# A change to a kernel

A Trainium2 kernel in raw Bass. Each change is traced through the code before it is run; then its result is given, and at the end why.

## The inputs

From the reference program:

~~~python
D_MODEL = 1024
BATCH = 1
SEQ = 256
DEPTH = 2
HG_HEADS = 4
HG_DK = 128
HG_DV = 128
HG_WIDTH = HG_HEADS * HG_DV
HG_CHUNK = 64
DA_HEADS = 4
DA_HEAD_DIM = 64
DA_V_DIM = 2 * DA_HEAD_DIM
DA_WIDTH = DA_HEADS * DA_V_DIM
Q_BLOCK = 128
D_FF = 2816
N_EXPERTS = 8
TOP_K = 2
D_FF_EXPERT = 3584
N_DENSE = (DEPTH + 1) // 2
N_MOE = DEPTH // 2
ADA_CHUNKS = 6
EPS = 1e-6
IN_SIZES = (HG_HEADS * HG_DK, HG_HEADS * HG_DK, HG_WIDTH, HG_WIDTH,
            DA_HEADS * 2 * DA_HEAD_DIM, DA_HEADS * 2 * DA_HEAD_DIM, DA_WIDTH,
            D_MODEL, D_MODEL)
D_IN = sum(IN_SIZES)
MLA_HEADS = 8
MLA_NOPE_DIM = 64
MLA_ROPE_DIM = 32
MLA_V_DIM = 64
MLA_Q_RANK = 384
MLA_KV_RANK = 256
MLA_QK_DIM = MLA_NOPE_DIM + MLA_ROPE_DIM
MOBA_HEADS = 8
MOBA_HEAD_DIM = 64
MOBA_WIDTH = MOBA_HEADS * MOBA_HEAD_DIM
MOBA_BLOCK = 256
MOBA_TOPK = 3
MOBA_Q_CHUNK = 16
CONV_CH = 512
CONV_WIDTH = 31
FFN_CONV_WIDTH = 3
ATTN_Q_BLOCK = 128
ROPE_THETA = 10000.0
NORM_EPS = 1e-6
N_BRANCH = 3
def setup_inputs(seed=0):
    out = dict(first_inputs(seed))
    for name, value in second_inputs(seed + 1).items():
        if name != "x":
            out[name + "_2"] = value
    return out
def setup_inputs(seed=0):
    import zlib
    import numpy as np
    out = dict(_drawn_inputs(seed))
    spreads = {}
    factors = {'hgrn_norm_g': 4.047,
     'da_qnorm_g': 4.707,
     'da_knorm_g': 4.013,
     'da_subln_g': 4.055,
     'b_mod_2': 3.053,
     'mix_norm_g_2': 6.86,
     'mla_q_norm_g_2': 8.0,
     'mla_kv_norm_g_2': 8.0,
     'mla_qn_nope_g_2': 8.0,
     'mla_qn_rope_g_2': 8.0,
     'mla_kn_nope_g_2': 8.0,
     'mla_kn_rope_g_2': 8.0,
     'moba_qn_g_2': 8.0,
     'moba_kn_g_2': 8.0,
     'conv_dw_b_2': 8.0,
     'conv_ln_g_2': 8.0,
     'conv_ln_b_2': 8.0,
     'b_conv_pw2_2': 8.0,
     'ffn_norm_g_2': 3.091,
     'ffn_dw_b_2': 7.153}
    for name, (base, spread) in spreads.items():
        noise = np.random.default_rng([zlib.crc32(name.encode()), seed]).standard_normal(out[name].shape)
        drawn = base * np.exp(spread * noise) if base else spread * noise
        out[name] = __import__('jax').numpy.asarray(drawn.astype(out[name].dtype))
    for name, factor in factors.items():
        out[name] = (out[name] * factor).astype(out[name].dtype)
    return out
~~~

## The kernel

This version passes the check below. Parts that the changes do not touch are left out, as marked.

~~~python
from contextlib import ExitStack
import math
import numpy as np
import concourse.bass as bass
from concourse import mybir
ALU = mybir.AluOpType
ACT = mybir.ActivationFunctionType
F32 = mybir.dt.float32
I32 = mybir.dt.int32
AX = mybir.AxisListType
P = 128
T = 256
# ... lines 13 to 16 left out
FF_U = D_FF // 256
# ... lines 18 to 21 left out
EXPERT_CHUNKS = FE_U + DOWN_K
FE_S = FE_U // 2
PAIR_CHUNKS = 2 * EXPERT_CHUNKS
PAIRS = EXPERTS // 2
CONV_W = 31
RING = 4
SLOT = 4096
MODS = 3
EARLY_MODS = 24
ROUND_RING = 6
GBANKS = 3
NEG = -1.0e30
LEVELS = (1, 2, 4, 8, 16, 32, 64)
LAM_INIT = [0.8 - 0.6 * math.exp(-0.3 * l) for l in range(2)]
def column_map():
    at, n = {}, 0
    def put(name, width):
        nonlocal n
        at[name] = (n, width)
        n += width
    put("c1", 8)
    put("quarters", 1)
    put("c2", 8)
    for l in range(2):
        for name, width in (("mix_g", 8), ("ffn_g", 8), ("lb", 4), ("hg_g", 1), ("qn_g", 1), ("kn_g", 1), ("lam", 4),
                            ("sub_g", 1), ("mod_b", 48)):
            put(f"a{l}_{name}", width)
    put("router", 64)
    for l in range(2):
        for name, width in (("mix_g", 8), ("ffn_g", 8), ("mod_b", 48), ("ql_g", 3), ("kl_g", 2), ("qn_g", 1),
                            ("qr_g", 1), ("kn_g", 1), ("kr_g", 1), ("bq_g", 1), ("bk_g", 1), ("dw_w", 4 * CONV_W),
                            ("dw_b", 4), ("ln_g", 4), ("ln_b", 4), ("pw_b", 8), ("fw", 132), ("fb", 44)):
            put(f"b{l}_{name}", width)
    return at, n
def constant_map():
    at, n = {}, 0
    def put(name, width):
        nonlocal n
        at[name] = (n, width)
        n += width
    for name, width in (("ident", 128), ("ones", 256), ("blk64", 128), ("blk32", 128), ("rot64", 128),
                        ("rot32", 128), ("mask", 256), ("levels", 128 * len(LEVELS)), ("alibi", 4 * 256),
                        ("before", 64), ("earlier", 128), ("slots", 128), ("slots64", 128), ("width", 8), ("rank", 8), ("freq64", 1), ("freq32", 1)):
        put(name, width)
    return at, n
def constants():
    at, n = constant_map()
    c = np.zeros((P, n), np.float32)
    p, f = np.arange(P)[:, None], np.arange(P)[None, :]
    def put(name, value):
        o, w = at[name]
        c[:, o:o + w] = value
    put("ident", p == f)
    put("ones", 1.0)
    put("blk64", p // 64 == f // 64)
    put("blk32", p // 32 == f // 32)
    for w in (64, 32):
        h = w // 2
        same = p // w == f // w
        put(f"rot{w}", np.where(same & (p == f + h), -1.0, 0.0) + np.where(same & (p == f - h), 1.0, 0.0))
    dist = (P + p - np.arange(T)[None, :]).astype(np.float32)
    put("mask", np.where(dist < 0, NEG, 0.0))
    put("levels", np.concatenate([(p // (2 * s) == f // (2 * s)) & (p % (2 * s) < s) & (f % (2 * s) >= s)
                                  for s in LEVELS], 1))
    put("alibi", np.concatenate([np.where(dist < 0, NEG, -np.float32(8.0 * 2.0 ** (-8.0 * (h + 1) / 4)) * dist)
                                 for h in range(4)], 1))
    e, j = np.arange(8)[:, None], np.arange(8)[None, :]
    put("earlier", p < f)
    put("slots", np.arange(P, dtype=np.float32)[None, :])
    put("slots64", np.arange(P, dtype=np.float32)[None, :] % 64)
    put("rank", (np.arange(8) // 2 + 4 * (np.arange(8) % 2)).astype(np.float32)[None, :])
    put("width", np.where(np.arange(8) % 2, 64.0, np.where(np.arange(8), 96.0, 128.0)).astype(np.float32)[None, :])
    put("before", (j < e).astype(np.float32).reshape(1, 64))
    for name, w in (("freq64", 64), ("freq32", 32)):
        inv = (1.0 / (np.float32(10000.0) ** (np.arange(0, w, 2, dtype=np.float32) / np.float32(w)))).astype(np.float32)
        put(name, inv[np.arange(P) % (w // 2)][:, None])
    return c
LV = (0,) + LEVELS + (128,)
PHASES = ("n_sq", "n_sum", "n_fin", "n_turn", "n_rope", "h_prep", "h_span", "h_mul", "h_mm", "h_post", "h_out",
          "a_load", "a_soft", "a_weigh", "a_turn", "a_out", "a_copy", "lam_in", "lam_sum", "lam_out", "c_sub", "logits",
# ... lines 102 to 108 stand in the diff
    def chunk(name, idx, width):
        c = dict(id=(name,) + tuple(idx), n=state["chunk"], slot=state["chunk"] % RING, name=name, idx=idx, width=width)
        state["chunk"] += 1
        return c
    def unit(parts, rhs, evac, load, free, mode="F", tile=0, ready=(), after=()):
        u = dict(kind="unit", g=state["bank"], bank=state["bank"] % 2, parts=parts, rhs=rhs, evac=evac,
                 load=load, free=free, mode=mode, tile=tile, ready=ready, after=after)
        state["bank"] += 1
        return u
    def side(kind, **kw):
        s = {"kind": kind, "s": state["side"], "needs": [], **kw}
        state["side"] += 1
        return s
    def fence():
        state["fence"] += 1
        return dict(kind="fence", n=state["fence"])
    def adas(layer, lo, hi):
        out = []
        for a in range(lo, hi):
            out.append(dict(kind="ada", n=state["ada"], layer=layer, a=a))
            state["ada"] += 1
        return out
    def f_units(name, idx, kt, cols, rhs, evacs, ready=()):
        c = chunk(name, idx, kt * cols)
        n = len(evacs)
        return [unit([(c, kt, cols, 256 * j, 0)], rhs, evacs[j], [c] if j == 0 else [], [c] if j == n - 1 else [],
                     ready=ready) for j in range(n)]
    def t_units(c, kt, cols, col, rhs, evacs, load, ready=()):
        return [unit([(c, kt, cols, col, 0)], rhs, evacs[t], load if t == 0 else [], [c] if t == 1 else [], mode="T",
                     tile=t, ready=ready) for t in range(2)]
    def merge(units, sides, lead=0, every=1):
        out, i, n = [], 0, -1
        for u in units:
            out.append(u)
            n += u["kind"] == "unit"
            if u["kind"] == "unit" and n >= lead and (n - lead) % every == 0 and i < len(sides):
                out.append(sides[i])
                i += 1
        return out + sides[i:]
    def spread(items, extra):
        out, i, n = [], 0, 0
        units = sum(it["kind"] == "unit" for it in items)
        for it in items:
            out.append(it)
            if it["kind"] == "unit":
                n += 1
                while i * units < n * len(extra):
                    out.append(extra[i])
                    i += 1
        return out
    def between(items, extra):
        out, i = [], 0
        for n, it in enumerate(items):
            out.append(it)
            while i * len(items) < (n + 1) * len(extra) and i < len(extra):
                out.append(extra[i])
                i += 1
        return out
    def ph(kind, **kw):
        return dict(kind=kind, **kw)
    def small_norm(tag, src, nt, gain, inv, bank, tmp, total=False, mat="ones", const=1.0, post=None, need=(),
                   sum_after=(), y_after=(), col0=0, turn=None, turn_after=(), fin_after=()):
        return dict(tag=tag, src=src, nt=nt, gain=gain, inv=inv, bank=bank, room=tmp[0], sq=tmp[1], y=tmp[2], total=total, mat=mat,
                    const=const, post=post, need=list(need), sum_after=list(sum_after), y_after=list(y_after),
                    col0=col0, turn=turn, turn_after=list(turn_after), fin_after=list(fin_after))
    def lane(tag, what, v, Q, K, scale, bank, last, sm, tmp, need, vneed):
        return dict(tag=tag, what=what, v=v, Q=Q, K=K, scale=scale, bank=bank, last=last, sm=sm, tmp=tmp,
                    need=list(need), vneed=list(vneed), tiles=[(i, q) for i in range(4) for q in range(2)])
    def step(ln, k):
        pe = []
        if 0 <= k - 2 < 8:
            pe.append(ph("a_out", ln=ln, k=k - 2))
        if 0 <= k - 1 < 8:
            pe.append(ph("a_turn", ln=ln, k=k - 1))
        if k < 8:
            pe.append(ph("a_load", ln=ln, k=k))
        return pe
    def fin(ln, k):
        return [ph("a_soft", ln=ln, k=k), ] if k < 8 else []
    def give(ln, k):
# ... lines 189 to 191 left out
    def score(units, slots, tail=()):
        out = []
        for i, u in enumerate(units):
            out.append(u)
            out.extend(slots.get(i, []))
        assert all(i < len(units) for i in slots), sorted(slots)
# ... lines 198 to 203 left out
    def s_unit(S, parts, rhs, evac, load, free, pair=0):
        u = unit(parts, rhs, evac, load, free, mode="S")
        u.update(bank=(ff_bank(), ff_bank()), S=S, mix=state["mixed"], pair=pair, sums=u["g"] - pair, room=0, read=None)
# ... lines 207 to 211 left out
    def glu_units(S, name, pre, nu, evacs, halves):
        out = h_units(chunk(name, pre + (0,), SLOT), DK, "h", halves)
        for u in out:
            u["bank"] = ff_bank()
        out[1]["half_bank"] = out[0]["bank"]
        readers = []
        for i in range(1, nu):
            c = chunk(name, pre + (i,), SLOT)
            ea, eb = evacs(i)
            parts = [[(c, DK, 512, col, 0)] for col in (0, 256)]
            if i in UP_MIXED[S]:
                pair = [s_unit(S, parts[0], "h", ea, [c], [])]
                pair.append(s_unit(S, parts[1], "h", eb, [], [c], pair=1))
                n = UP_MIXED[S].index(i)
                for u in pair:
                    u.update(room=n % 2)
                if n >= 2:
                    pair[0]["read"] = readers[n - 2]
                readers.append(pair[1]["g"])
                if n == 0:
                    out.insert(-1, ph("t_mix", S=S, rhs="h"))
                out.insert(-1, ph("w_mix", unit=pair[0]))
                out += pair
            else:
                out.append(unit(parts[0], "h", ea, [c], []))
                out[-1]["bank"] = ff_bank()
                out.append(unit(parts[1], "h", eb, [], [c]))
                out[-1]["bank"] = ff_bank()
        return out
    def down_units(S, name, pre, kt, rhs, evacs, before, split):
        out, half = [], kt // 2
        for i in range(4):
            cs = [chunk(name, pre + (i, k), half * 256) for k in range(2)]
            parts = [(cs[0], half, 256, 0, 0), (cs[1], half, 256, 0, half)]
            if i in DOWN_MIXED[S]:
                out.append(s_unit(S, parts, rhs, evacs(i), cs, cs))
                if i > DOWN_MIXED[S][0]:
                    out[-1]["read"] = out[-2]["g"]
            elif i < 3 or not split:
                out.append(unit(parts, rhs, evacs(i), cs, cs))
                out[-1]["bank"] = ff_bank()
            else:
                out += [unit(parts, rhs, evacs(i), cs if u == 0 else [], cs if u == 1 else [], mode="H", tile=u)
                        for u in range(2)]
                for u in out[-2:]:
                    u["bank"] = ff_bank()
        out[0]["kready"] = {kt - 2 - 2 * i: ("hid", before - 2 * i) for i in range(4)}
        return out
    def mixes(S, downs, slots):
        for n, i in enumerate(DOWN_MIXED[S]):
            at = slots.setdefault(i - 1 if n else -1, [])
            at[0:0] = [ph("w_mix", unit=downs[i])] if n else [ph("t_mix", S=S, rhs="hid"), ph("w_mix", unit=downs[i])]
    def out_units(name, l, layer, last):
        c = chunk(name, (l, 0), SLOT)
        out = [unit([(c, DK, 512, 256 * j, 0)], "h", evac("resid", layer, 16, 2 * j), [c] if j == 0 else [],
                    [c] if j == 1 else []) for j in range(2)]
        out += h_units(chunk(name, (l, 1), SLOT), DK, "h", [evac("resid", layer, 16, 4)] * 2)
        out[0]["kready"] = {2 * u: ("y", last[u]["g"]) for u in range(4)}
        return out
    def leave(S, whole, split, cut, slots, at, layer, gain, shift, room):
        sq = lambda lo, hi, half, need: ph("x_sq", S=S, lo=lo, hi=hi, half=half, need=need, room=room)
        sums = lambda lo, hi, half: ph("x_sum", S=S, lo=lo, hi=hi, half=half, room=room)
        def rest(half):
            return [ph("x_fin", S=S, half=half, room=room), ph("x_mul", S=S, half=half, room=room, after=[]),
                    ph("x_aff", S=S, half=half, layer=layer, shift=shift)]
        if cut == 6:
            slots.setdefault(0, []).append(ph("tables"))
        early = [("evac", u["g"]) for u in whole]
        slots.setdefault(at, []).extend([ph("acol", S=S, layer=layer, gain=gain, scale=shift + 8),
                                         sq(0, cut, 0, early), sq(0, cut, 1, early)] +
                                        [ph("x_add", S=S, lo=0, hi=cut, half=half, room=room) for half in range(2)])
        slots.setdefault(at + 1, []).extend([sums(0, cut, 0), sums(0, cut, 1),
                                             sq(cut, 8, 0, [("evac", split[0]["g"])]),
                                             ph("x_add", S=S, lo=cut, hi=8, half=0, room=room)])
        split[1]["mid"] = {(12 if cut == 4 else 9): [sums(cut, 8, 0)]}
        read = rest(0)
        read[1]["after"] = [("unit", split[0]["g"])]
        slots[at + 1].extend(read)
        slots.setdefault(at + 2, []).extend([sq(cut, 8, 1, [("evac", split[1]["g"])]),
                                             ph("x_add", S=S, lo=cut, hi=8, half=1, room=room)])
        read = rest(1)
        read[1]["after"] = [("unit", split[1]["g"])]
        slots[at + 2].extend(read)
        return {(12 if cut == 4 else 9): [sums(cut, 8, 1)]}
    def enter(S, units, mid):
        for half in range(2):
            units[half]["kready"] = {k: ("h", S, half, k) for k in range(DK)}
        if mid:
            units[0]["mid"] = mid
    def whole_norm(S, layer, gain, shift, room, need):
        out = [ph("acol", S=S, layer=layer, gain=gain, scale=shift + 8)]
        out += [ph("x_sq", S=S, lo=0, hi=8, half=half, need=need, room=room) for half in range(2)] + [ph("tables")]
        for half in range(2):
            out += [ph("x_sum", S=S, lo=0, hi=8, half=half, room=room), ph("x_fin", S=S, half=half, room=room),
                    ph("x_mul", S=S, half=half, room=room, after=[]),
                    ph("x_aff", S=S, half=half, layer=layer, shift=shift)]
        return out
    plan.append(side("start", needs=[]))
    def first_mod(i):
        return dict(kind="first_mod", i=i, load=[chunk("first_mods", (i,), SLOT)])
    begin = whole_norm("a0m", 0, "a0_mix_g", 0, "a", [])
    pick = lambda kind: [it for it in begin if it["kind"] == kind]
    plan += [first_mod(0), first_mod(1)] + pick("x_sq") + pick("tables")
    plan += [ph("mod_cols", i=0)] + pick("x_sum") + [ph("mod_cols", i=1)]
    for half in range(2):
        plan += [pick("x_fin")[half], pick("x_mul")[half]]
    plan += [first_mod(2), first_mod(3), ph("mod_cols", i=2), ph("mod_cols", i=3)] + pick("acol") + pick("x_aff")
    mid = None
    for l in range(2):
        pre = f"a{l}"
        w, A = "w_in1", f"a{l}"
        z = h_units(chunk(w, (l, 1), SLOT), DK, "h", [evac("act", "Copy", "z", 0) for u in range(2)])
        enter(f"a{l}m", z, mid)
        dq = f_units(w, (l, 4), DK, 512, "h", [evac("act", "Copy", "dq", u) for u in range(2)])
        dk = f_units(w, (l, 5), DK, 512, "h", [evac("act", "Copy", "dk", u) for u in range(2)])
        q = f_units(w, (l, 0), DK, 512, "h", [evac("act", "Copy", "q", u) for u in range(2)])
        cd = chunk(w, (l, 6), SLOT)
        dv = t_units(cd, DK, 512, 0, "h", [evac("act", "Copy", "dv", u) for u in range(2)], [cd])
        cv = chunk(w, (l, 2), SLOT)
        v = t_units(cv, DK, 512, 0, "h", [evac("act", "Copy", "v", u) for u in range(2)], [cv])
        hg = f_units(w, (l, 3), DK, 512, "h", [evac("act", "Copy", "hg", u) for u in range(2)])
        gates = []
        for i in range(4):
            gates += f_units(w, (l, 7 + i), DK, 512, "h",
                             [evac("act", "Copy", "ga" if i < 2 else "gb", 2 * (i % 2) + u) for u in range(2)])
        gates[-1]["open"] = ("ga", "gb")
        gone = gates[-1]["g"]
        def landed(units):
            return [("evac", u["g"]) for u in units]
        n_z = small_norm(A + "z", "z", 4, f"{pre}_hg_g", 1.0 / 128, 0, ("hb", 0, 2048), post=("mul", "hg"),
                         need=[("h_out", A)] + landed(hg), sum_after=[("h_out", A)])
        n_dq = small_norm(A + "dq", "dq", 4, f"{pre}_qn_g", 1.0 / 64, 2, ("tmp", 0, 1024), mat="blk64",
                          need=landed(dq))
        n_dk = small_norm(A + "dk", "dk", 4, f"{pre}_kn_g", 1.0 / 64, 2, ("tmp", 0, 1024), mat="blk64",
                          need=landed(dk) + [("n_done", A + "dq")], sum_after=[("n_done", A + "dq")],
                          y_after=[("n_done", A + "dq")])
        ln = lane(A, "diff", "dv", "dq", "dk", 64 ** -0.5, 2, 4, 20, ("soft", 0),
                  [("n_done", A + "dq"), ("n_done", A + "dk")], landed(dv))
        n_do = small_norm(A + "do", "dq", 4, f"{pre}_sub_g", 1.0 / 128, 2, ("tmp", 0, 1024),
                          const=1.0 - LAM_INIT[l], need=[("a_copy", A, 7)],
                          sum_after=[("a_copy", A, 7)])
        pa = f_units("w_pa", (l,), 4, 1024, "z", [evac("gate", "ga", u, 0) for u in range(4)],
                     ready=[("n_done", A + "z")])
        pa[0]["after"] = [("gates_open", gone, "ga")]
        pb = f_units("w_pb", (l,), 4, 1024, "dq", [evac("gate", "gb", u, 1) for u in range(4)],
                     ready=[("n_done", A + "do")])
        pb[0]["after"] = [("gates_open", gone, "gb")]
        o = out_units("w_o1", l, l, pb)
        slots = {i: [] for i in range(34)}
        lam = dict(l=l, tag=A)
        slots[0] += [ph("lam_in", **lam)]
        slots[1] += [ph("h_prep", l=l, tag=A, need=landed(z))]
        if l == 0:
            slots[2] += [ph("consts")]
        slots[2] += [ph("lam_sum", **lam)]
        slots[3] += [ph("lam_out", **lam), ph("n_sq", nm=n_dq)]
        slots[4] += [ph("n_sum", nm=n_dq), ph("n_fin", nm=n_dq)]
        slots[5] += [ph("n_sq", nm=n_dk), ph("h_span", tag=A, i=1)]
        slots[6] += [ph("n_sum", nm=n_dk), ph("n_fin", nm=n_dk)]
        slots[7] += [ph("h_mul", tag=A, i=1, need=landed(q)), ph("h_span", tag=A, i=2)]
        for k in range(10):
            at = slots[8 + k]
            if k < 9:
                at += [ph("h_mm", tag=A, i=k, need=landed(q))]
            at += step(ln, k) + fin(ln, k)
            if k < 9:
                at += [ph("h_post", tag=A, i=k)]
            if 2 <= k + 1 < 9:
# ... lines 380 to 386 left out
        if l == 0:
            rest = adas(0, 16, 40)
            at = (3, 4, 4, 5, 6, 6, 7, 8, 10, 12, 14, 16) + tuple(range(18, 30))
# ... lines 390 to 392 left out
        for j, it in zip(at, rest):
            slots[j].append(it)
        assert len(at) == len(rest)
        mid = leave(f"a{l}f", o[:2], o[2:], 4, slots, 31, l, f"{pre}_ffn_g", 24, "a")
        if l == 0:
            plan.extend(score(z + dq + dk + q + dv + v + hg + gates + pa + pb + o, slots))
            items = glu_units("a0f", "f13", (), FF_U, lambda i: (evac("glu_a", i), evac("glu_b", i)),
                              [evac("glu_h")] * 2)
            enter("a0f", items, mid)
            last = items[-1]["g"]
            plan.extend(spread(items, adas(0, 40, 48) + adas(1, 0, 28)))
            downs = down_units("a0f", "f2", (), 22, "hid", lambda i: evac("resid", l, 40, 2 * i), last, True)
            slots = {0: adas(1, 28, 32), 1: adas(1, 32, 36)}
            mixes("a0f", downs, slots)
            mid = leave("a1m", downs[:3], downs[3:], 6, slots, 2, 1, "a1_mix_g", 0, "a")
            plan.extend(slots.pop(-1, []))
            plan.extend(score(downs, slots))
        else:
            slots[33] += [ph("logits")] + [items for n in sorted(mid) for items in mid[n]]
# ... lines 412 to 415 left out
            mid = None
    for l in range(2):
        pre, L = f"b{l}", 2 + l
        w, B = "w_in2", f"b{l}"
        def landed(units):
            return [("evac", u["g"]) for u in units]
        lat = h_units(chunk(w, (l, 0), SLOT), DK, "h", [evac("act", "Copy", "lat", 0) for u in range(2)])
        enter(f"b{l}m", lat, mid)
# ... lines 424 to 480 left out
        units = lat + ca + cg + mq + mk + mv + uq + kn + va + gates + m_out + pw + l_out + o
        slots = {i: [] for i in range(len(units))}
# ... lines 483 to 490 left out
        mv[0]["mid"] = {4: [ph("n_sum", nm=n_mk), ph("n_turn", nm=n_mq)]}
# ... lines 492 to 499 left out
        l_at = tuple(range(22, 32))
# ... lines 501 to 513 left out
        for j, it in zip((2, 3, 4, 5) + tuple(22 + 22 * j // (len(rest) - 4) for j in range(len(rest) - 4)), rest):
# ... lines 515 to 520 left out
        mid = leave(f"b{l}f", o[:2], o[2:], 4, slots, len(units) - 3, L, f"{pre}_ffn_g", 24, "b")
        plan.extend(score(units, slots))
        items = glu_units(f"b{l}f", "up", (l,), FF_U, lambda i: (evac("fir_a", l, i), evac("fir_b", l, i)),
                          [evac("fir_h", l, 0)] * 2)
        enter(f"b{l}f", items, mid)
        last = items[-1]["g"]
        plan.extend(spread(items, adas(3, 0, 16) if l == 0 else []))
# ... lines 528 to 532 left out
        if l == 0:
            mid = leave("b1m", downs[:3], downs[3:], 6, slots, 2, 3, "b1_mix_g", 0, "b")
        plan.extend(slots.pop(-1, []))
        plan.extend(score(downs, slots))
    plan.append(dict(kind="end", stores=[u["g"] for u in downs]))
    mixed = [it for it in plan if it["kind"] == "unit" and it["mode"] == "S"]
    for n, it in enumerate(mixed):
# ... lines 540 to 563 left out
    def now(self):
        return self.book.count.get(self.name, 0)
# ... lines 566 to 571 left out
    def now(self):
        return self.n * self.book.whole.get(self.name, 1) + self.book.count.get(self.name, 0)
# ... lines 574 to 603 left out
def build(nc, arrays, out, book, ccols, ccons):
# ... lines 605 to 608 left out
    with ExitStack() as ctx:
# ... lines 610 to 612 left out
        hT = sb("hT", [P, 8, T])
# ... lines 614 to 752 left out
        def turn_of(S):
            return ("a0m", "a0f", "a1m", "a1f", "b0m", "b0f", "b1m", "b1f").index(S)
# ... lines 755 to 795 left out
        vector_done, rows_loaded = sem("vector_done"), sem("rows_loaded")
# ... lines 797 to 800 left out
        done = {"PE": tensor_done, "ACT": scalar_done, "DVE": vector_done}
# ... lines 802 to 807 left out
        before, after = (plan[:cut[0]], plan[cut[0] + 1:]) if cut else (plan, [])
# ... lines 809 to 871 left out
        def _(pe):
# ... lines 873 to 888 left out
            def unit(it):
# ... lines 890 to 913 left out
                elif it["mode"] == "H":
                    half, mid, count = it["tile"], it.get("mid", {}), 0
                    for j in range(it["parts"][0][2] // P):
                        n = 0
                        for c, kt, width, col0, k0 in it["parts"]:
                            pe.wait_ge(slot_loaded[c["slot"]], w.at("loaded", c["n"]))
                            wt = ring[:, c["slot"], 0:kt * width].rearrange("p (k n) -> p k n", n=width)
                            for k in range(kt):
                                for ready in mid.get(count, ()):
# ... lines 923 to 929 left out
                else:
# ... lines 931 to 933 left out
                    for k in range(kt):
                        for item in it.get("mid", {}).get(k, ()):
# ... lines 936 to 938 left out
                last.then_inc(tensor_done, w.step(("unit", g), *[("used", c["n"]) for c in it["free"]]))
# ... lines 940 to 970 left out
                product(two, 2, sum4, b22).then_inc(tensor_done, w.step(("unit", g), *[("used", c["n"]) for c in it["free"]]))
# ... lines 972 to 1342 left out
                    act.wait_ge(tensor_done, w.at("unit", g))
# ... lines 1344 to 1358 left out
                    act.wait_ge(tensor_done, w.at("unit", g))
# ... lines 1360 to 1367 left out
                    act.wait_ge(tensor_done, w.at("unit", g))
# ... lines 1369 to 1371 left out
                    act.wait_ge(tensor_done, w.at("unit", g))
# ... lines 1373 to 1383 left out
                    act.wait_ge(tensor_done, w.at("unit", g))
# ... lines 1385 to 1389 left out
                    act.wait_ge(tensor_done, w.at("unit", g))
# ... lines 1391 to 1544 left out
                        x_fin(it)
                    elif kind == "x_aff":
                        x_aff(it)
                    elif kind == "n_sq":
                        n_sq(it["nm"])
                    elif kind == "n_fin":
                        n_fin(it["nm"])
                    elif kind == "h_prep":
                        h_prep(it)
                    elif kind == "h_span":
                        need(("h_span", it["tag"], it["i"]))
                        A(R["e"], R["e"], ACT.Exp).then_inc(scalar_done, w.step(("h_exp", it["tag"], it["i"])))
                    elif kind == "h_out":
                        need(("h_out_sums", it["tag"]))
                        A(R["z"], psum[:, GBANKS:GBANKS + 2, :].rearrange("p b (a t) -> p (b a) t", t=T),
                          ACT.Copy).then_inc(scalar_done, w.step(("h_out", it["tag"])))
                    elif kind == "a_turn":
                        a_turn(it["ln"], it["k"])
                    elif kind == "a_soft":
                        a_soft(it["ln"], it["k"])
                    elif kind == "lam_out":
                        need(("lam_sum", it["tag"]))
                        A(small[:, 2:4], sbank(-1)[:, 0:2], ACT.Exp).then_inc(scalar_done, w.step(("lam_exps", it["tag"])))
                    elif kind == "tables":
                        log_exp()
                    elif kind == "consts":
                        act.wait_ge(inputs_loaded, w.at("inputs"))
                        A(c_rows[:, :], c_rows[:, :], ACT.Silu).then_inc(scalar_done, w.step(("silu_rows", 0)))
                        A(second_rows, second_rows, ACT.Silu).then_inc(scalar_done, w.step(("silu_second",)))
                        log_exp()
                    elif kind == "rope_tables":
                        for j, name in enumerate(("64", "32")):
                            need(("angle", j))
                            A(R["sin" + name], R["cos" + name], ACT.Sin).then_inc(scalar_done, w.step(("sin", j)))
                            A(R["cos" + name], R["cos" + name], ACT.Sin, scale=0.5).then_inc(scalar_done, w.step(("half", j)))
                        log_exp()
                    elif kind in PHASES:
                        pass
                    else:
                        if kind == "start":
                            act.wait_ge(columns_loaded, w.at("columns"))
                            A(act_c[:, :, :], col("c1", 0, 8).unsqueeze(2).to_broadcast([P, 8, 32]), ACT.Silu).then_inc(
                                scalar_done, w.step(("silu_c",)))
                            act.wait_ge(x_loaded, 16)
                        elif kind == "router":
                            router(it)
                            continue
                        w.mark("side", it["s"], w.name)
            run(before)
            if after:
                act.wait_ge(vector_done, w.at("passes"))
                n_passes = act.value_load(passes[0:1, 0:1], min_val=1, max_val=3)
                with act.Fori(0, n_passes) as p:
                    r = Rounds("ACT", book, p)
                    for q in range(PAIRS):
                        pair(r, q)
                    act.wait_ge(tensor_round, r.all_of("PE"))
                    act.wait_ge(vector_round, r.all_of("DVE"))
            run(after)
        @block.vector
        def _(dve):
            w = Count("DVE", book)
            def begin(it):
                if it["s"]:
                    dve.wait_ge(vector_done, w.at("side", it["s"] - 1, "DVE"))
                    dve.wait_ge(tensor_done, w.at("side", it["s"] - 1, "PE"))
                    dve.wait_ge(scalar_done, w.at("side", it["s"] - 1, "ACT"))
                for key in it["needs"]:
                    dve.wait_ge(done[w.by(*key)], w.at(*key))
            def fence(it):
                w.mark("fence", it["n"], "DVE")
                dve.wait_ge(tensor_done, w.at("fence", it["n"], "PE"))
                dve.wait_ge(scalar_done, w.at("fence", it["n"], "ACT"))
            def need(*keys):
                for key in keys:
                    dve.wait_ge(done[w.by(*key)], w.at(*key))
            V = nc.vector
            def t_mix(it):
                S, rhs = it["S"], it["rhs"]
                b11, b12, b21, b22 = four(rhs)
                t1, t2, t3, t4 = TOKENS[S[0], rhs]
                if rhs == "h":
                    need(("h", S, 0, 3), ("h", S, 1, 3), ("h", S, 1, 7))
                else:
                    dve.wait_ge(vector_done, w.now())
                V.tensor_tensor(t1, b12, b11, ALU.subtract).then_inc(vector_done, w.step())
                V.tensor_tensor(t3, b22, b12, ALU.subtract).then_inc(vector_done, w.step())
                dve.wait_ge(vector_done, w.now() - 1)
                V.tensor_tensor(t2, b22, t1, ALU.subtract).then_inc(vector_done, w.step())
                dve.wait_ge(vector_done, w.now())
                V.tensor_tensor(t4, b21, t2, ALU.subtract).then_inc(vector_done, w.step(("t_mix", S, rhs)))
            waiting = []
            def fir_rest(it):
                (kind, l, i), g = it["evac"], it["g"]
                b = 4 * (i % 2) + (2 if kind == "fir_b" else 0)
                need(("fir_0", g))
                for tap in (1, 0):
                    dve.wait_ge(vector_done, w.now())
                    d = 2 - tap
                    for j in range(2):
                        tile = (0 if kind == "fir_a" else 22) + 2 * i + j
                        o = R["fir"][:, b + j, d:T]
                        V.scalar_tensor_tensor(out=o, in0=R["raw"][:, 2 * (it["mix"] % 2) + j, 0:T - d],
                                               scalar=col(f"b{l}_fw", tap * 44 + tile), in1=o, op0=ALU.mult,
                                               op1=ALU.add).then_inc(vector_done, w.step(("fir_sum", g)))
                if kind == "fir_b":
                    need(("fir_silu", g))
                    dve.wait_ge(vector_done, w.now())
                    a = 4 * (i % 2)
                    V.tensor_tensor(R["hid"][:, 2 * i:2 * i + 2, :], R["fir"][:, a:a + 2, :], R["fir"][:, a + 2:a + 4, :],
                                    ALU.mult).then_inc(vector_done, w.step(("fir_used", g + 2), ("fir_used", g + 1), ("hid", g)))
            def mixed_unit(it):
                e, g, (one, two) = it["evac"], it["g"], it["bank"]
                if e[0] == "glu_a":
                    out = R["silu"][:, 2 * (e[1] % 2):2 * (e[1] % 2) + 2, :]
                elif e[0] == "glu_b":
                    out = R["hid"][:, 2 * e[1]:2 * e[1] + 2, :]
                else:
                    out = R["raw"][:, 2 * (it["mix"] % 2):2 * (it["mix"] % 2) + 2, :]
                out = out.rearrange("p a t -> p (a t)").rearrange("p (b n) -> p b n", n=P)
                need(("first", g))
                V.tensor_tensor(out[:, 0:2, :], firsts[it["mix"] % 2].unsqueeze(1).to_broadcast([P, 2, P]),
                                hbank(one)[:, 1:3, :], ALU.add).then_inc(vector_done, w.step(("evac_one", g)))
                need(("unit", g))
                dve.wait_ge(vector_done, w.now())
                V.tensor_tensor(sums, out[:, 1:2, :].to_broadcast([P, 2, P]), hbank(two)[:, 0:2, :], ALU.add).then_inc(
                    vector_done, w.step())
                dve.wait_ge(vector_done, w.now())
                V.tensor_tensor(out[:, 1:3, :], sums, hbank(two)[:, 2:4, :], ALU.add).then_inc(vector_done, w.step())
                V.tensor_tensor(out[:, 3, :], sums[:, 1, :], hbank(two)[:, 0, :], ALU.add).then_inc(
                    vector_done, w.step(("evac", g)))
                if e[0] == "glu_b":
                    i = e[1]
                    need(("glu_a", g - 1))
                    dve.wait_ge(vector_done, w.now())
                    hid = R["hid"][:, 2 * i:2 * i + 2, :]
                    V.tensor_tensor(hid, hid, R["silu"][:, 2 * (i % 2):2 * (i % 2) + 2, :], ALU.mult).then_inc(
                        vector_done, w.step(("hid", g)))
                elif e[0] in ("fir_a", "fir_b"):
                    if e[0] == "fir_a":
                        waiting.append(it)
                    else:
                        fir_rest(waiting.pop())
                        fir_rest(it)
                elif e[0] == "resid":
                    _, layer, at, t0 = e
                    dve.wait_ge(vector_done, w.now())
                    for j in range(2):
                        x = R["x"][:, t0 + j, :]
                        V.scalar_tensor_tensor(out=x, in0=out[:, 2 * j:2 * j + 2, :].rearrange("p b n -> p (b n)"),
                                               scalar=ada[:, layer % 2, at + t0 + j:at + t0 + j + 1], in1=x, op0=ALU.mult,
                                               op1=ALU.add).then_inc(vector_done, w.step(("evac", g)))
            def unit(it):
                e, g = it["evac"], it["g"]
                kind = e[0]
                if it["mode"] == "S":
                    mixed_unit(it)
                    return
                if kind in ("act", "glu_a"):
                    return
                if kind == "conv_in":
                    if e[1] == "Sigmoid":
                        u = e[2]
                        dve.wait_ge(scalar_done, w.at("evac", g))
                        cu = R["cu"][:, 2 * u:2 * u + 2, CONV_W - 1:PADT]
                        V.tensor_tensor(cu, cu, R["conv_gate"][:, 2 * u:2 * u + 2, :], ALU.mult).then_inc(vector_done, w.step(("conv_gate_used", g)))
                        w.mark("evac_all", g)
                    return
# ... lines 1713 to 1759 left out
                dve.wait_ge(tensor_done, w.at("unit", g))
# ... lines 1761 to 1802 left out
            def acol_of(it):
                S = it["S"]
                n = turn_of(S)
                if n >= 2:
                    S2 = ("a0m", "a0f", "a1m", "a1f", "b0m", "b0f", "b1m", "b1f")[n - 2]
# ... lines 1808 to 2025 left out
            def router(it):
# ... lines 2027 to 2031 left out
                L, E = logits.rearrange("p (t e) -> p t e", t=2), exps.rearrange("p (t e) -> p t e", t=2)
# ... lines 2033 to 2306 left out
                    dve.wait_ge(tensor_round, r.all_of("PE"))
# ... lines 2308 to 2330 left out
def lay_out(i):
# ... lines 2332 to 2417 left out
    return {k: np.ascontiguousarray(v) for k, v in a.items()}
def program(bacc, shapes, book):
    nc = bacc.Bacc("TRN2", target_bir_lowering=False, num_devices=1)
    aps = {k: nc.dram_tensor("in_" + k, s, d, kind="ExternalInput").ap() for k, (s, d) in shapes.items()}
# ... lines 2422 to 2424 left out
def kernel(**inputs):
    import concourse.bacc as bacc
    from concourse.bass_utils import run_bass_kernel_spmd
    arrays = lay_out({k: np.asarray(v) for k, v in inputs.items()})
    shapes = {k: (v.shape, mybir.dt.from_np(v.dtype)) for k, v in arrays.items()}
# ... lines 2430 to 2433 left out
    r = run_bass_kernel_spmd(nc, [{"in_" + k: v for k, v in arrays.items()}], core_ids=[0])
    y = r.results[0]["xT_out"]
    return np.ascontiguousarray(y.transpose(2, 1, 0).reshape(1, T, D))
~~~

## The check

Each version is built for the chip and then run in the instruction-level simulator with its race detector on. The run must end, and the outputs must be finite and agree with the reference within bounds. A version can fail by a data race, a semaphore race, a deadlock, NaN or inf, wrong values, a read of memory that it has not written, or a refusal by the build. The simulator fills memory that was never written with NaN and refuses most reads of bytes that still belong to an earlier tile.

## Change 1, to the kernel above

~~~diff
--- before.py
+++ after.py
@@ -102,7 +102,7 @@
           "rope_tables", "tables", "consts", "mod_cols", "acol", "x_sq", "x_sum", "x_fin", "x_mul", "x_aff", "x_add",
           "n_add", "c_add", "t_mix", "w_mix")
 FF_BANKS = (0, 1, 2, 5, 6, 7)
-UP_MIXED = {"a0f": tuple(range(2, 11)), "b0f": tuple(range(2, 11)), "b1f": tuple(range(2, 11))}
+UP_MIXED = {"a0f": tuple(range(1, 11)), "b0f": tuple(range(1, 11)), "b1f": tuple(range(1, 11))}
 DOWN_MIXED = {"a0f": (1, 2), "b0f": (1, 2), "b1f": (1, 2)}
 def make_plan():
     plan, state = [], {"chunk": 0, "bank": 0, "side": 0, "ada": 0, "fence": 0, "ff": 0, "mixed": 0}
~~~

### Trace

1. The diff has one hunk. `UP_MIXED` goes from `range(2, 11)` to `range(1, 11)` for a0f, b0f and b1f. It moves up-projection chunk i=1 from two plain units to an `s_unit` pair, and moves the first `t_mix`/`w_mix`. Touched: PSUM `ff_bank()` picks, `mix` numbers, `room`, `read`, and the order of items returned by `glu_units`.

2. Numbers of units. `FF_U = 2816 // 256 = 11`, so i runs 1..10. Each i yields two units in either form, and `s_unit` calls `unit`, so every `g` is unchanged. Keys such as `("fir_used", g + 2)`, `("glu_a", g - 1)` and `("hid", before - 2 * i)` keep their meaning.

3. Parity of `mix`. Does `2 * (it["mix"] % 2)` in `raw` and `firsts` change sides? The pairs per block go from 9 to 10, so 18 units become 20. With two mixed down units per block, 20 becomes 22. Both are even, so a-units stay on one side and b-units on the other. This closes.

4. Banks. A plain unit takes one `ff_bank()` and an `s_unit` takes two. The up phase goes from 2 + 2 + 36 = 40 picks to 2 + 40 = 42. The six `FF_BANKS` therefore rotate differently into the down units. The wait on a bank's previous reader is in left-out lines, so this stays undecided.

5. Rooms. `n = UP_MIXED[S].index(i)`: i=1 gives n=0, room 0; i=2 gives n=1, room 1; i=3 gives n=2, `read = readers[0]`; i=10 gives n=9, room 1, `read = readers[7]`. `readers` holds one entry per pair, so indices fit. This closes.

6. Item order, by hand. `out = h_units(...)` gives [h0, h1].
 - Before the change, i=1 appended two plain units: [h0, h1, u1a, u1b]. Then i=2 ran `out.insert(-1, ph("t_mix", ...))` and the same for `w_mix`, giving [h0, h1, u1a, t_mix, w_mix, u1b, pair...].
 - After it, i=1 has n == 0 with out = [h0, h1]. `insert(-1)` puts `t_mix` before h1, then `w_mix` before h1: [h0, t_mix, w_mix, h1, pair...].

7. Can `t_mix` on VectorE wait for something issued later? It needs `("h", S, 0, 3)`, `("h", S, 1, 3)`, `("h", S, 1, 7)`. The half-1 `x_fin`, `x_mul`, `x_aff` are in `slots[at + 2]`, earlier in the plan. Their last sums are the `mid` of `units[0]`, issued inside h0, which is still at index 0. No cycle shows; this closes.

8. Who else uses positions in that list? The callers run `enter("a0f", items, mid)` and `enter(f"b{l}f", items, mid)`. In `enter`: `for half in range(2): units[half]["kready"] = {k: ("h", S, half, k) for k in range(DK)}`. Now `items[0]` is h0 and `items[1]` is the `t_mix` dict. The half-1 `kready` lands on `t_mix`, whose printed VectorE body never looks at it. The unit h1 is at index 3 and gets none.

9. Does another wait cover h1's read of half 1 of h?
 - h0's `kready` names half 0 only.
 - The `mid` in h0 is `x_sum` of half 1, which produces what `x_fin`, then `x_mul` and `x_aff` of half 1 consume. Those writes to h come after it, so TensorE having passed it orders nothing.
 - `half_bank` concerns h0's PSUM bank. `slot_loaded` for the shared chunk was met by h0.
 - `glu_units` passes no `ready` to `h_units` here.
 - `t_mix` waits for `("h", S, 1, 7)`, but on VectorE; TensorE takes h1 from its own stream, and only the later mixed products need `t_mix`'s tokens.
 The Trainium skill's overview says engines run in parallel with their own streams and synchronize only through semaphores. The general entry lines of TensorE's `unit` are left out; nothing printed supplies this wait.

10. First trip, a0f: TensorE ends h0, including the half-1 sums, and goes to h1, reading `h` tokens 128..255 for k = 0..7 while the norm's final steps, which start only after those sums, still write them. Those columns otherwise hold the previous phase's h, which is initialized, so no NaN need follow. b0f and b1f repeat the pattern.

11. Weighing. The lost `kready` leaves h1's reads unordered against the half-1 writes of h on every schedule. Stale values could also give wrong numbers, but the race detector meets the unordered access first. The bank rotation stays uncertain and comes later. Forecast: a data race on the second half of h in a0f.

Verdict before the run: it fails with a data race (chance of passing: 4 in 100).

### Result

The version failed with a data race.

~~~text
RaceCondition: Single-core race (core 0)
READ(hT) without proper synchronization with prior op WRITE(hT) which is DVE instruction #267, but this READ is only synchronized with DVE instructions through #263.
Prior Instruction I-19168 : DVE TensorTensor wait:S[tensor_done]>=86 out=[dt.float32@hT_set+128:[[2048, 128], [256, 4], [1, 128]]] in=[dt.float32@xT_set+128:[[2048, 128], [256, 4], [1, 128]], dt.float32@work_set+13568:[[23168, 128], [0, 4], [1, 128]]] op=AluOpType.mult  update:S[vector_done]++1
Current Instruction I-2639 :  PE Matmult wait:S[slot3_loaded]>=80 out=[dt.float32@psum_set+512:[[4096, 128], [1, 128]]] in=[dt.float32@hT_set+128:[[2048, 128], [1, 128]], dt.float32@ring_set+12288:[[16384, 128], [1, 128]]] start_tensor_calc=True stop_tensor_calc=False tile_size=(128, 128) tile_position=(0, 0) 
~~~

## Trying a fix

Step 8 found it: DVE #267 multiplies xT into hT at +128, half 1, and the PE Matmult reading hT+128 into psum+512 is h1's first product, synchronized only through #263. Keeping h1 at index 1 restores its `kready` and keeps `t_mix` behind h1.

~~~diff
--- before.py
+++ after.py
@@ -229,7 +229,6 @@
                     pair[0]["read"] = readers[n - 2]
                 readers.append(pair[1]["g"])
-                if n == 0:
-                    out.insert(-1, ph("t_mix", S=S, rhs="h"))
-                out.insert(-1, ph("w_mix", unit=pair[0]))
+                at = max(len(out) - 1, 2)
+                out[at:at] = ([ph("t_mix", S=S, rhs="h")] if n == 0 else []) + [ph("w_mix", unit=pair[0])]
                 out += pair
             else:
~~~

For i=1 the position is max(1, 2) = 2, so the list becomes h0, h1, `t_mix`, `w_mix`, pair, and `enter` gives both halves their waits. Later chunks keep the old position before the last unit. All ten mixed pairs stay in each block. The remaining risks are the earlier first use of the mixing room and the bank picks shifted by two, whose waits rest on left-out lines; a fault there could have been hidden. A pass is likelier than not. Chance of passing: 72 in 100.

The patched version passed the check.

The pass confirms that keeping h1 at index 1 gives its reads their order, and that the bank picks and the mixing room hold in the simulator; the patched version was not run on a chip. The lines in which TensorE turns `kready` into waits are left out, so that part rests on the two runs. The patch cures the fault and keeps all ten mixed pairs. It gives up placing `t_mix` and the first `w_mix` ahead of h1. `enter` still attaches waits by list position, so it is another place to mend.

## Why change 1 failed

The rule that decides the case comes from the code: `units[half]["kready"] = ...` hands out waits by list position, so indices 0 and 1 must name the two H units. Before the change, the first insert came when two plain units already followed them, which kept both in place.

A chip could be harmed too: the Trainium skill's architecture overview says engines run in parallel and synchronize only through semaphores, so stale h could be multiplied (not run).

The trace in hindsight. The forecast was right. Steps 6, 8 and 9 decided it and hold: the insert order, the keys landing on `t_mix`, and the absence of another wait for half 1 of h. Recounted: 40 and 42 bank picks, 18 to 20 up units, and room 1 with `readers[7]` for i=10 all hold. Step 3 assumed how `state["mixed"]` advances, in left-out lines; step 4 left the bank waits undecided, and step 9 noted that the entry lines of TensorE's `unit` are left out. The message confirms step 9. The patched version keeps the ten mixed pairs, so the bank doubt of step 4 is settled for the simulator only.

To carry over. When a change alters where phases are inserted into a unit list, check every caller that attaches waits by list index, such as `units[half]["kready"]`, and confirm that each index still names the unit which reads the data.
